# A change to a kernel

A Trainium2 kernel in raw Bass. Each change is traced through the code before it is run; then its result is given, and at the end why.

## The inputs

From the reference program:

~~~python
D_MODEL = 1024
BATCH = 1
SEQ = 256
DEPTH = 2
N_MIXERS = 2
N_NSA_LAYERS = (DEPTH + N_MIXERS - 1) // N_MIXERS
N_SSD_LAYERS = DEPTH // N_MIXERS
NSA_HEADS = 16
NSA_HEAD_DIM = 64
NSA_KV_GROUPS = 4
NSA_HEADS_PER_GROUP = NSA_HEADS // NSA_KV_GROUPS
COMP_BLOCK = 32
COMP_STRIDE = 16
COMP_HIDDEN = 256
SEL_BLOCK = 64
N_SELECT = 16
N_LOCAL_BLOCKS = 2
WINDOW = 512
N_BRANCHES = 3
WIN_Q_BLOCK = 128
SEL_Q_BLOCK = 16
NSA_Q_DIM = NSA_HEADS * NSA_HEAD_DIM
NSA_KV_DIM = NSA_KV_GROUPS * NSA_HEAD_DIM
NSA_PROJ_DIM = NSA_Q_DIM + 2 * N_BRANCHES * NSA_KV_DIM + NSA_HEADS * N_BRANCHES
SSD_EXPAND = 2
SSD_D_INNER = SSD_EXPAND * D_MODEL
SSD_HEAD_DIM = 64
SSD_HEADS = SSD_D_INNER // SSD_HEAD_DIM
SSD_GROUPS = 4
SSD_STATE = 128
SSD_CONV = 4
SSD_CHUNK = 128
SSD_CONV_DIM = SSD_D_INNER + 2 * SSD_GROUPS * SSD_STATE
SSD_PROJ_DIM = SSD_D_INNER + SSD_CONV_DIM + SSD_HEADS
FFN_HIDDEN = 2816
FFN_CONV = 3
RMS_EPS = 1e-6
NEG_INF = -1e30
SEL_FORCE = 1e9
DEPTH_2 = 1
CHUNK = 64
def setup_inputs(seed=0):
    out = dict(first_inputs(seed))
    for name, value in second_inputs(seed + 1).items():
        if name != "x":
            out[name + "_2"] = value
    return out
def setup_inputs(seed=0):
    import zlib
    import numpy as np
    out = dict(_drawn_inputs(seed))
    spreads = {}
    factors = {'ssd_conv_b': 2.93,
     'ssd_d': 3.053,
     'mem_norm_2': 35.19,
     'norm_pre_mix_2': 3.568,
     'norm_post_mix_2': 6.568,
     'norm_pre_ffn_2': 14.532,
     'norm_post_ffn_2': 91.483,
     'gdn_out_norm_2': 75.183}
    for name, (base, spread) in spreads.items():
        noise = np.random.default_rng([zlib.crc32(name.encode()), seed]).standard_normal(out[name].shape)
        drawn = base * np.exp(spread * noise) if base else spread * noise
        out[name] = __import__('jax').numpy.asarray(drawn.astype(out[name].dtype))
    for name, factor in factors.items():
        out[name] = (out[name] * factor).astype(out[name].dtype)
    return out
~~~

## The kernel

This version passes the check below. Parts that the changes do not touch are left out, as marked.

~~~python
import numpy as np
import concourse.bass as bass
from concourse import mybir
from contextlib import ExitStack
PROJ = [(hp, n) for hp in range(4) for n in range(4 - hp // 2)] + [(2, 3), (3, 3)]
def _plan():
    p = []
    def add(name, k0, nk, *cols):
        p.append((name, k0, nk, cols))
    def nsa_kv(i):
        add("nsa_in", 0, 8, (1024 + 256 * i, 256))
    for i in range(4):
# ... lines 13 to 111 left out
    def up(self, sem, *event, by=1):
        self.n[sem] = self.n.get(sem, 0) + by
        self.made[(sem, *event)] = self.n[sem]
        return self.handles(sem), by
    def at(self, sem, *event):
        return self.handles(sem), self.made.get((sem, *event), 1)
# ... lines 118 to 120 left out
    def then_inc(self, sem, by):
        return self
    def wait_ge(self, sem, value):
        return self
# ... lines 125 to 131 left out
    def wait_ge(self, sem, value):
        if self.seen.get(id(sem), 0) < value:
            self.seen[id(sem)] = value
            self.e.wait_ge(sem, value)
# ... lines 136 to 158 left out
class Split:
    def __init__(self, piece, ends):
        self.piece, self.ends, self.p = piece, ends, 0
    def one(self):
        if self.p < self.ends[-1]:
            self.piece(self.p)
            self.p += 1
    def to(self, chunk):
        while self.p < self.ends[min(chunk, len(self.ends) - 1)]:
            self.one()
def walk(order, streams, split):
    for c in order:
        if c == "T":
            split.one()
# ... lines 173 to 177 left out
def run(steps):
    for _ in steps:
        pass
PW, NRAW, NHL, AHEAD = 1024, 3, 4, 3
def build(nc, wall, x_d, mem_d, cols_d, rows_d, masks_d, neg_d, out_d):
# ... lines 183 to 186 left out
    ACTF = mybir.ActivationFunctionType
# ... lines 188 to 197 left out
    ENDS = np.cumsum([-(-n // PW) for n in sizes]).tolist()
    root = ExitStack()
    with root:
# ... lines 201 to 208 left out
        def up(sem, *event, by=1):
            return counts[0].up(sem, *event, by=by)
        def at(sem, *event):
            return counts[0].at(sem, *event)
# ... lines 213 to 217 left out
        banks = [root.enter_context(nc.psum_tensor(f"bank{i}", [128, 512], f32)) for i in range(8)]
# ... lines 219 to 231 left out
        xT = [sb([128, 8, 256], f32r, name="xT") for _ in range(2)]
# ... lines 233 to 235 left out
        xs = sb([128, 1024], name="xs")
        grow2 = sb([128, 1024], name="grow2")
        gains = (grow, grow2)
        ident, tri, tri64, blk64 = (masks[:, 128 * i:128 * i + 128] for i in range(4))
# ... lines 240 to 283 left out
        oT = [[x[:, :, 128 * t:128 * t + 128] for x in xT] for t in range(2)]
# ... lines 285 to 313 left out
        xde = xs[:, 0:512]
        y1 = xs[:, 512:1024]
# ... lines 316 to 350 left out
        DT = xs[:, :].rearrange("p (h t n) -> p h t n", h=8, t=2)
# ... lines 352 to 365 left out
        def wof(i):
            return [w[i % NHL][:, 0:sizes[i]].rearrange("p (k n) -> p k n", k=plan[i][2]) for w in (whi, wlo)]
        def low_on(i):
            return "pool.low" if i in POOL_LOW else "dve.low"
        def sp_load(e, i):
            if i >= NRAW:
                j = i - NRAW
                e.wait_ge(*at("act.high", ENDS[j] - 1))
                e.wait_ge(*at(low_on(j), ENDS[j] - 1))
            src = wall[offs[i]:offs[i] + 128 * sizes[i]].rearrange("(p n) -> p n", p=128)
            e.dma_start(raw[i % NRAW][:, 0:sizes[i]], src).then_inc(*up(f"raw{i % NRAW}", i, by=16))
        def act_high(e, p):
# ... lines 378 to 381 left out
            e.activation(whi[i % NHL][:, o:o + w], raw[i % NRAW][:, o:o + w], ACTF.Copy).then_inc(*up("act.high", p))
        def dve_low(e, p):
# ... lines 384 to 386 left out
            e.wait_ge(*at("act.high", p))
            e.tensor_tensor(wlo[i % NHL][:, o:o + w], raw[i % NRAW][:, o:o + w], whi[i % NHL][:, o:o + w],
                            SUB).then_inc(*up("dve.low", p))
        def pool_low(e, p):
# ... lines 391 to 393 left out
            e.wait_ge(*at("act.high", p))
            e.tensor_tensor(wlo[i % NHL][:, o:o + w], raw[i % NRAW][:, o:o + w], whi[i % NHL][:, o:o + w],
                            SUB).then_inc(*up("pool.low", p))
        def pe_three(e, out, a, b, start, stop):
            e.matmul(out, a[1], b[0], start=start, stop=False)
            e.matmul(out, a[0], b[1], start=False, stop=False)
            return e.matmul(out, a[0], b[0], start=False, stop=stop)
        def pe_ready(e, i):
            e.wait_ge(*at(low_on(i), ENDS[i] - 1))
        def pe_fm(e, i, bank, layer=None):
            pe_ready(e, i)
            w = wof(i)
            for m in range(2):
                for k in range(8):
                    if layer is not None and m == 0 and k % 4 == 0:
                        pe_input(e, layer, 1, k // 4)
                    t = pe_three(e, banks[bank][:, 256 * m:256 * m + 256], [v[:, k, 128 * m:128 * m + 128] for v in w],
                                 [x[:, k, :] for x in xT], k == 0, k == 7)
                if m == 0:
                    yield
            t.then_inc(*up("pe.proj", i))
        def pe_tm(e, i, bank, n, layer=None):
            pe_ready(e, i)
            w = wof(i)
            for s in range(2):
                if layer is not None:
                    pe_input(e, layer, s, 1)
                for k in range(8):
                    t = pe_three(e, banks[bank][:, 256 * s:256 * s + n], [x[:, k, 128 * s:128 * s + 128] for x in xT],
# ... lines 423 to 426 left out
        def pe_few(e, i, bank, n, layer=None):
            pe_ready(e, i)
            w = wof(i)
            for k in range(8):
                if layer is not None and k % 4 == 0:
                    pe_input(e, layer, 1, k // 4)
                r = pe_three(e, banks[bank][0:n, 0:256], [v[:, k, :] for v in w], [x[:, k, :] for x in xT], k == 0, k == 7)
            r.then_inc(*up("pe.proj", i))
        def pe_few_turn(e, src, bank, n):
            for t in range(2):
                r = e.matmul(banks[bank][:, 256 * t:256 * t + n], src[0:n, 128 * t:128 * t + 128], masks[0:n, 0:n],
                             start=True, stop=True)
            return r
        def pe_down(e, t, i, src, ks, base, start, stop, k0=0):
            pe_ready(e, i)
            w = wof(i)
            for n in range(2):
                for kk in range(2):
                    k = ks[kk]
                    d = pe_three(e, banks[base + n][:, :], [a[:, k, 128 * t:128 * t + 128] for a in src],
# ... lines 447 to 449 left out
            d.then_inc(*(up("pe.proj", i) if t else up("pe.proj", i, "first")))
        def act_gain(e, i, name):
            e.dma_start(gains[i][:, :], rowsrc(name)).then_inc(*up(f"gain{i}", name, by=16))
        def xs_of(k, t):
            return xs1 if t and k != 4 else xs
# ... lines 455 to 467 left out
        def dve_add_norm(e, a, t, gain, done):
            rv = rr[:, 2 * t:2 * t + 1]
            mp = halves(xs1 if t else xs)
# ... lines 471 to 495 left out
        def act_norm_sums(e, k, t, src, ready):
            if "act.norm" in counts[0].n:
                e.wait_ge(*last("act.norm"))
            for n in range(2):
                e.wait_ge(*at(*ready[n]))
                e.activation(sqj[:, 512 * n:512 * n + 512], src[:, 512 * n:512 * n + 512], ACTF.Square, scale=1.0 / 32,
# ... lines 502 to 509 left out
        def dve_norm_gain(e, k, t, n, src, gain, ready, turned=None):
# ... lines 511 to 514 left out
            e.tensor_tensor(halves(xs_of(k, t))[n], halves(src)[n], grow2[:, 512 * n:512 * n + 512], MUL).then_inc(
                *up("dve.norm", "y", k, t, n))
        def dve_norm_scale(e, k, t):
            e.wait_ge(*at("pool.norm", "sum", k, t))
            for n, v in enumerate(halves(xs_of(k, t))):
                e.wait_ge(*at("dve.norm", "y", k, t, n))
                e.tensor_scalar(v, v, rr[:, 2 * t + 1:2 * t + 2], None, MUL).then_inc(*up("dve.norm", "xs", k, t, n))
        def dve_norm(e, k, t, src, gain, ready, turned=None):
            dve_norm_gain(e, k, t, 0, src, gain, ready, turned)
            dve_norm_sums(e, k, t)
            dve_norm_gain(e, k, t, 1, src, gain, ready, turned)
# ... lines 526 to 528 left out
        def pe_norm_turn(e, k, t):
            for n in range(2):
                e.wait_ge(*at("dve.norm", "xs", k, t, n))
                for j in range(4):
                    c = 4 * n + j
                    r = e.transpose(tl(turn_bank(k, t, n), j), tl(xs_of(k, t), c), ident)
# ... lines 535 to 537 left out
        def act_norm_high(e, k, t, ns=range(2)):
            for n in ns:
                e.wait_ge(*at("pe.norm", k, t, n))
                e.activation(xT[0][:, 4 * n:4 * n + 4, 128 * t:128 * t + 128], four(turn_bank(k, t, n)),
                             ACTF.Copy).then_inc(*up("act.norm", "high", k, t, n))
        def dve_norm_low(e, k, t, ns=range(2)):
            for n in ns:
                hi, lo = [x[:, 4 * n:4 * n + 4, 128 * t:128 * t + 128] for x in xT]
                e.wait_ge(*at("act.norm", "high", k, t, n))
                e.tensor_tensor(lo, four(turn_bank(k, t, n)), hi, SUB).then_inc(*up("dve.norm", "low", k, t, n))
        def pe_input(e, k, t, n):
            e.wait_ge(*at("dve.norm", "low", k, t, n))
        def hready(a, t):
            return [("dve.norm", "h", a, t, n) for n in range(2)]
        def act_boundary(e, split, a, k, done, upto, early=0):
            for t in range(2):
                act_add_norm(e, a, t, done[t])
                for _ in range(early * t):
                    split.one()
                act_norm_sums(e, k, t, h[:, t, :], hready(a, t))
                if not early * t:
                    split.one()
                act_norm_high(e, k, t)
            split.to(upto)
        def dve_boundary(e, split, a, k, gain, gain2, done, upto, early=0, late=0):
            for t in range(2):
                if t:
                    for _ in range(early):
                        split.one()
                dve_add_norm(e, a, t, gain, done[t])
                dve_norm(e, k, t, h[:, t, :], gain2, hready(a, t))
                for _ in range(late * t):
                    split.one()
                dve_norm_low(e, k, t)
            split.to(upto)
# ... lines 573 to 576 left out
        def pe_busy(e, bank, n):
            for _ in range(n):
                e.matmul(banks[bank][:, 0:350], identb[:, :], negb[:, 0:350], start=True, stop=True)
        def pe_boundary(e, k, a=None):
            pe_norm_turn(e, k, 0)
# ... lines 582 to 602 stand in the diff
                            e.wait_ge(*at("dve.ffn", "tap", f, j - 4, s, 2, 1))
                        elif s == 0:
# ... lines 605 to 611 stand in the diff
                if mid:
                    mid(g)
                for t in range(2):
                    for j in held:
                        e.wait_ge(*at("dve.ffn", "low", f, j))
                        pe_down(e, t, c + j, gT, (2 * j, 2 * j + 1), 2 * t, j == 0, j == 10)
        def act_tap(e, f, j, s, dst):
            b = banks[ffn_banks(j)[s]][:, :].rearrange("p (m n) -> p m n", m=2)
            d = dst[:, :].rearrange("p (m n) -> p m n", m=2)
            e.wait_ge(*at("pe.proj", F_UP[f] + 2 * j + s))
# ... lines 622 to 627 left out
        def dve_tap(e, f, j, s, dst):
            b = banks[ffn_banks(j)[s]][:, :].rearrange("p (m n) -> p m n", m=2)
            d = dst[:, :].rearrange("p (m n) -> p m n", m=2)
# ... lines 631 to 636 left out
                    e.scalar_tensor_tensor(d[:, m, z:256], b[:, m, 0:256 - z], col(CONV[f], c + 2 - z), d[:, m, z:256], MUL,
                                           ADD).then_inc(*up("dve.ffn", "tap", f, j, s, z, m))
        def act_ffn(e, split, f, mid=None):
# ... lines 640 to 646 stand in the diff
                if CONV[f]:
                    act_tap(e, f, j, 1, cg[u])
                    e.wait_ge(*at("dve.ffn", "tap", f, j, 1, 2, 1))
# ... lines 650 to 657 left out
                e.activation(f2(gT[0][:, 2 * j:2 * j + 2, :]), pr[u][:, :], ACTF.Copy).then_inc(
                    *up("act.ffn", "high", f, j))
            for g, held in enumerate(down_groups()):
                if mid:
                    mid(g)
                for n, j in enumerate(held):
                    split.to(F_DOWN[f] + j + min(AHEAD, NHL - 1 - n))
        def dve_ffn(e, split, f, mid=None):
            c = F_UP[f]
            for j in range(11):
                u = j % 2
                split.to(c + 2 * j + AHEAD)
                if CONV[f]:
                    dve_tap(e, f, j, 0, cv[u])
                split.to(c + 2 * j + 1 + AHEAD)
# ... lines 673 to 684 left out
                e.wait_ge(*at("act.ffn", "high", f, j))
                e.tensor_tensor(f2(gT[1][:, 2 * j:2 * j + 2, :]), pr[u][:, :], f2(gT[0][:, 2 * j:2 * j + 2, :]),
                                SUB).then_inc(*up("dve.ffn", "low", f, j))
            for g, held in enumerate(down_groups()):
                if mid:
                    mid(g)
                for n, j in enumerate(held):
                    split.to(F_DOWN[f] + j + min(AHEAD, NHL - 1 - n))
        def ffn_done(f):
            return [(F_DOWN[f] + 10, "first"), (F_DOWN[f] + 10,)]
        C_OUT = at_mat["nsa_out"]
# ... lines 696 to 709 left out
        def pe_first(e):
            w = wof(0)
            out = [banks[0][:, 256 * m:256 * m + 256] for m in range(2)]
            for n in range(2):
                e.wait_ge(*at("act.high", n))
                for t in range(2):
                    e.wait_ge(*at("act.norm", "high", 0, t, n))
                for m in range(2):
                    for k in range(4 * n, 4 * n + 4):
                        e.matmul(out[m], w[0][:, k, 128 * m:128 * m + 128], xT[0][:, k, :], start=(m, k) == (0, 0), stop=False)
            for n in range(2):
                e.wait_ge(*at("dve.low", n))
                pe_input(e, 0, 1, n)
                for m in range(2):
                    for k in range(4 * n, 4 * n + 4):
                        e.matmul(out[m], w[1][:, k, 128 * m:128 * m + 128], xT[0][:, k, :], start=False, stop=False)
                        r = e.matmul(out[m], w[0][:, k, 128 * m:128 * m + 128], xT[1][:, k, :], start=False,
                                     stop=(m, k) == (1, 7))
            r.then_inc(*up("pe.proj", 0))
        def pe_nsa_in(e):
            pe_first(e)
            run(pe_fm(e, 1, 1))
            run(pe_fm(e, 2, 2))
            run(pe_tm(e, 3, 3, 256))
            e.wait_ge(*at("dve.norm", "low", 0, 0, 0))
            pe_few(e, 4, 4, 48)
            for c4 in range(2):
                e.wait_ge(*at("dve.nsa", "tx", c4))
                q = pe_fm(e, QC[c4], QB[c4])
# ... lines 739 to 742 left out
                run(q)
        def act_nsa_in(e, split):
            for kv in range(2):
                split.to(kv + AHEAD)
                act_shift(e, kv)
            split.to(4 + AHEAD)
            e.wait_ge(*at("pe.proj", 4))
            e.activation(aP[0][0:48, 0:256], banks[4][0:48, 0:256], ACTF.Sigmoid).then_inc(*up("act.nsa", "sigmoid"))
            for c4 in range(2):
                split.to(5 + c4 + AHEAD)
                if c4 == 0:
                    e.wait_ge(*at("pe.nsa", "gates"))
                    e.activation(gates[:, :, :].rearrange("p t (b h) -> p t b h", b=3),
                                 banks[4][:, :].rearrange("p (t n) -> p t n", t=2)[:, :, 0:48].rearrange(
                                     "p t (h b) -> p t b h", b=3), ACTF.Copy).then_inc(*up("act.nsa", "gates"))
                act_q(e, c4)
        def act_q(e, c4):
            e.wait_ge(*at("pe.proj", QC[c4]))
            e.activation(f2(qT[:, 2 * c4:2 * c4 + 2, :]), banks[QB[c4]][:, :], ACTF.Copy, scale=0.125).then_inc(
# ... lines 762 to 770 left out
        def dve_nsa_in(e, split):
            for kv in range(2):
                split.to(kv + AHEAD)
                e.wait_ge(*at("pe.proj", kv))
                e.tensor_copy(Tx[:, 512 * kv:512 * kv + 512], banks[kv][:, :]).then_inc(*up("dve.nsa", "tx", kv))
            split.to(2 + AHEAD)
            dve_k(e, 0)
            split.to(3 + AHEAD)
            dve_v(e, 0)
            split.to(6 + AHEAD)
# ... lines 781 to 866 left out
        def pe_turn(e, n):
            k, W = heads_of(n)
            e.wait_ge(*at("dve.att", "scale", n))
            for kb in range(W // 128):
                for i in range(k):
                    r = e.transpose(tl(wbank(n), kb * k + i), tl(aP[place(n)], i * (W // 128) + kb), ident)
            r.then_inc(*up("pe.att", "turn", n))
        def act_turned(e, n):
            if copies(n) == "act.att":
# ... lines 876 to 878 left out
                e.activation(aPT[n % NPT][:, :], wbank(n)[:, :], ACTF.Copy).then_inc(*up("act.att", "turned", n))
# ... lines 880 to 909 left out
        def act_close(e, t):
            e.wait_ge(*at("pe.proj", KV[1][0] + 1))
            for a in range(2):
                e.wait_ge(*at("pe.att", "close", t, a))
                e.activation(oT[t][0][:, 4 * a:4 * a + 4, :], four(banks[6 + a]), ACTF.Copy).then_inc(
# ... lines 915 to 946 left out
        def pe_hidden(e, kv):
# ... lines 948 to 950 left out
            for c2 in range(2):
                yield
                i = C_CMP[kv] + c2
                pe_ready(e, i)
                w = wof(i)
# ... lines 956 to 958 left out
                for k in range(8):
                    j = 8 * c2 + k
                    r = pe_three(e, hb, [x[:, 60 * j:60 * j + 128] for x in X], [v[:, k, :] for v in w], j == 0, j == 15)
# ... lines 962 to 996 left out
        def act_hidden(e, kv):
# ... lines 998 to 1001 left out
            e.activation(X[0][:, 0:960], Xf, ACTF.Copy).then_inc(*up("act.cmp", "high", kv))
# ... lines 1003 to 1010 left out
            e.activation(hid[:, :], banks[0][0:60, 0:256], ACTF.Copy).then_inc(*up("act.cmp", "hid", kv))
# ... lines 1012 to 1020 left out
        def dve_hidden(e, kv):
# ... lines 1022 to 1027 left out
            e.wait_ge(*at("act.cmp", "high", kv))
# ... lines 1029 to 1051 left out
            if kv == 0:
                e.wait_ge(*at("pool.nsa", "kcz"))
                for par in range(2):
                    src = banks[0][64 * par:64 * par + 64, 0:60].rearrange("p (g c) -> p g c", g=4)[:, par::2, :]
                    e.tensor_copy(kcz[64 * par:64 * par + 64, par::2, :], src).then_inc(*up("dve.cmp", "kc", par))
# ... lines 1057 to 1061 left out
        def pool_hidden(e, kv):
# ... lines 1063 to 1068 left out
            for g in range(4):
                src = D2[kv][:, g, :].rearrange("p (c j e) -> p c j e", c=16, e=2)[:, :, :, 0]
                for hf in range(2):
                    r = e.tensor_tensor(xf[:, g, :, 8 * hf:8 * hf + 8], src[:, hf:hf + 15, :],
# ... lines 1073 to 1076 left out
        def pe_cmp_tile(e, t):
# ... lines 1078 to 1096 left out
            for a in range(2):
                r = e.transpose(banks[t][0:120, 128 * a:128 * a + 128], cp[:, t, 120 * a:120 * a + 120], ident)
# ... lines 1099 to 1101 left out
        def act_cmp_tile(e, t):
# ... lines 1103 to 1111 left out
            e.activation(cpT[:, t, :], banks[t][0:120, 0:256], ACTF.Copy).then_inc(*up("act.cmp", "turned", t))
# ... lines 1113 to 1224 left out
        def act_conv(e, sem, key, dst, bank, tile0, cname, stride, bias):
# ... lines 1226 to 1234 left out
        def dve_conv_tap(e, asem, sem, key, s, dst, bank, tile0, cname, stride):
# ... lines 1236 to 1244 left out
        def act_silu(e, asem, sem, key, dst, u):
            e.wait_ge(*at(sem, "tap", *key, 3, 1))
            e.activation(cvt[u], dst, ACTF.Tanh).then_inc(*up(asem, "tanh", *key))
        def dve_silu(e, asem, sem, key, dst, u):
            e.wait_ge(*at(asem, "tanh", *key))
            e.scalar_tensor_tensor(dst, cvt[u], 1.0, dst, ADD, MUL).then_inc(*up(sem, "silu", *key))
        def dve_soft_a(e, sem, dst, src, bias_row, n, sc):
            e.tensor_tensor(dst, src, bias_row.unsqueeze(1).to_broadcast([128, 2, n]), ADD).then_inc(*up(sem, "soft", 0))
            e.wait_ge(*last(sem))
            e.tensor_scalar(sc, dst, -1.0, None, MUL).then_inc(*up(sem, "soft", 1))
            e.wait_ge(*last(sem))
            e.tensor_tensor(sc, sc, dst, ALU.min).then_inc(*up(sem, "soft", 2))
# ... lines 1257 to 1261 left out
        def dve_soft_b(e, asem, sem, dst, sc):
            e.wait_ge(*at(asem, "soft", 1))
            e.scalar_tensor_tensor(dst, dst, 0.0, sc, ALU.max, ADD).then_inc(*up(sem, "soft", 3))
        C_S = at_mat["ssd_in"]
        C_DT = C_S + 1
        C_SO = at_mat["ssd_out"]
# ... lines 1268 to 1277 left out
        def pe_ssd_first(e):
# ... lines 1279 to 1284 left out
            for k in range(8):
                if k % 4 == 0:
                    e.wait_ge(*at("act.high", ENDS[C_S + 1] + k // 4))
# ... lines 1288 to 1295 left out
            pe_few_turn(e, xs, 3, 32).then_inc(*up("pe.ssd", "dt"))
# ... lines 1297 to 1311 left out
        def act_ssd_first(e, split):
# ... lines 1313 to 1315 left out
            e.activation(xs[0:32, 0:256], banks[3][0:32, 0:256], ACTF.Copy).then_inc(*up("act.ssd", "dt"))
# ... lines 1317 to 1321 left out
            e.activation(part[0], banks[7][0:96, 0:256], ACTF.Copy).then_inc(*up("act.ssd", "part", 0))
# ... lines 1323 to 1327 left out
            e.activation(part[1], rest[0], ACTF.Copy).then_inc(*up("act.ssd", "part", 1))
# ... lines 1329 to 1392 left out
        def act_ssd_conv(e, g, n):
            dst, bank, tiles = sconv(g, n)
# ... lines 1395 to 1419 left out
        def dve_ssd_conv(e, g, n):
            dst, bank, tiles = sconv(g, n)
# ... lines 1422 to 1428 left out
        def dve_z(e, g, i):
            dst = zs2[g % 2][:, :, 256 * i:256 * i + 256]
# ... lines 1431 to 1471 left out
        def pe_ssd_scan(e, g):
            xc, bcn = xc2[g % 2], bcn2[g % 2]
            for t in range(2):
# ... lines 1475 to 1490 left out
                if t == 0:
                    e.transpose(b6[:, 0:128], bcn[:, 0, 0:128], ident).then_inc(*up("pe.scan", "B", g))
# ... lines 1493 to 1518 left out
        def act_ssd_scan(e, g):
# ... lines 1520 to 1522 left out
            for t in range(2):
                yield
                if t == 0:
# ... lines 1526 to 1528 left out
                    e.activation(Bt[:, :], banks[6][:, 0:128], ACTF.Copy).then_inc(*up("act.scan", "Bt", g))
                yield
                if t == 0:
                    e.wait_ge(*at("pe.scan", "state", g))
                    e.wait_ge(*(at("pe.scan", "inter", g - 1) if g else at("pool.ssd", "segs", 1, 2)))
                    e.activation(stT[:, :], banks[5][:, :], ACTF.Copy).then_inc(*up("act.scan", "state", g))
# ... lines 1535 to 1545 left out
            for t in range(2):
# ... lines 1547 to 1550 left out
                r.then_inc(*up("act.scan", "high", g, t))
            yield
        def dve_ssd_scan(e, g):
# ... lines 1554 to 1584 left out
                    e.tensor_tensor(yy[t][:, :], yy[t][:, :], y1, ADD).then_inc(*up("dve.scan", "both", g))
# ... lines 1586 to 1598 left out
            for t in range(2):
                e.wait_ge(*at("act.scan", "high", g, t))
# ... lines 1601 to 1646 left out
        C_GO = at_mat["out2"]
# ... lines 1648 to 1706 left out
        def act_mem_turned(e, n):
# ... lines 1708 to 1710 left out
            e.activation(mPT[n % 2][:, :], banks[4 + n % 2][:, :], ACTF.Copy).then_inc(*up("act.mem", "turned", n))
# ... lines 1712 to 1757 left out
        def act_mem_end(e):
            for t in range(2):
                e.wait_ge(*at("pe.mem", "y", t))
                e.activation(ygT[0][:, 8:12, 128 * t:128 * t + 128], four(banks[4 + t]), ACTF.Copy).then_inc(
                    *up("act.mem", "high", t))
        def dve_mem_end(e):
            for t in range(2):
                e.wait_ge(*at("act.mem", "high", t))
# ... lines 1766 to 1769 left out
        def pe_gdn_in(e):
# ... lines 1771 to 1778 left out
            for i in range(2):
                q = pe_fm(e, C_G + 1 + i, 2 + i)
                next(q)
                if i == 0:
                    e.wait_ge(*at("act.gdn", "gates"))
                    pe_few_turn(e, xs, 0, 16).then_inc(*up("pe.gdn", "gates"))
# ... lines 1785 to 1803 left out
        def act_gdn_in(e, split, done):
# ... lines 1805 to 1817 left out
            e.activation(xs[0:16, 0:256], banks[0][0:16, 0:256], ACTF.Copy).then_inc(*up("act.gdn", "gates"))
# ... lines 1819 to 1822 left out
            for i in range(2):
                split.to(C_G + 1 + i + AHEAD)
                e.wait_ge(*at("pe.proj", C_G + 1 + i))
                e.activation(f2(qmT[:, 2 * i:2 * i + 2, :]), banks[2 + i][:, :], ACTF.Copy).then_inc(*up("act.gdn", "qm", i))
# ... lines 1827 to 1833 left out
            for n in range(2):
                e.wait_ge(*at("dve.gdn", "decay", n))
                e.activation(xs[:, 512 * n:512 * n + 512], xs[:, 512 * n:512 * n + 512], ACTF.Exp).then_inc(
                    *up("act.gdn", "decay", n))
        def dve_gdn_in(e, split, done):
# ... lines 1839 to 1847 left out
            for i in range(2):
                split.to(C_M + i + AHEAD)
                e.wait_ge(*at("pe.proj", C_M + i))
                e.tensor_copy(f2(kmT[:, 2 * i:2 * i + 2, :]), banks[4 + i][:, :]).then_inc(*up("dve.gdn", "km", i))
            for i in range(2):
                split.to(C_M + 2 + i + AHEAD)
# ... lines 1854 to 1859 left out
            split.to(C_G + AHEAD)
# ... lines 1861 to 1869 left out
            split.to(C_G + 2 + AHEAD)
# ... lines 1871 to 1888 left out
        def pj(hp, n):
            return PROJ.index((hp, n))
# ... lines 1891 to 1897 left out
        def pe_gproj(e, j):
# ... lines 1899 to 1903 left out
            yield from (pe_fm(e, C_G + 3 + j, j % 2) if n < 3 else pe_tm(e, C_G + 3 + j, j % 2, 256))
            for _ in range(5 if n < 3 else 2):
                yield
        def act_gproj(e, j):
# ... lines 1908 to 1916 left out
            if n < 3:
# ... lines 1918 to 1921 left out
                act_silu(e, "act.gproj", "dve.gproj", (j,), conv_of(j)[0], CONVS.index(j) % 2)
# ... lines 1923 to 1926 left out
        def dve_gproj(e, j):
# ... lines 1928 to 1930 left out
            if n < 3:
# ... lines 1932 to 1934 left out
                dve_silu(e, "act.gproj", "dve.gproj", (j,), conv_of(j)[0], CONVS.index(j) % 2)
            else:
                dst = zt2[hp % 2][:, :, :]
                e.wait_ge(*at("act.gproj", "z", hp))
                e.scalar_tensor_tensor(dst, dst, 1.0, banks[j % 2][:, :].rearrange("p (t n) -> p t n", t=2), ADD,
# ... lines 1940 to 1959 left out
        def pe_chain(e, hp):
# ... lines 1961 to 1970 left out
            for x, i, t in X:
                r = e.transpose(w512(B)[:, x, :], kT[:, i, 128 * t:128 * t + 128], ident)
# ... lines 1973 to 1997 left out
            for x, i, t in X:
                r = e.transpose(w512(B)[:, x, :], vT[:, i, 128 * t:128 * t + 128], ident)
# ... lines 2000 to 2003 left out
            for x, i, t in X:
                for p0 in both:
                    r = e.matmul(w64(half_bank(A, 0))[p0:p0 + 64, x, :], Ct[0][p0:p0 + 64, x, :],
                                     ident[p0:p0 + 64, p0:p0 + 64], start=True, stop=True)
# ... lines 2008 to 2081 left out
            for x, i, t in X:
                r = e.transpose(w512(B)[:, x, :], vn[:, x, :], ident)
            r.then_inc(*up(pe, "turn", hp))
            yield
        def act_chain(e, hp):
# ... lines 2087 to 2099 left out
            for x in range(4):
                i, t = x // 2, x % 2
                r = e.activation(c["kbg"][:, x, :], w512(B)[:, x, :], ACTF.Copy, scale=eG[:, t, 2 * hp + i:2 * hp + i + 1])
# ... lines 2103 to 2108 left out
            for x in range(4):
                r = e.activation(c["vb"][:, x, :], w512(B)[:, x, :], ACTF.Copy, scale=c["sk"][:, x:x + 1])
# ... lines 2111 to 2113 left out
            for l in range(1, 6):
# ... lines 2115 to 2117 left out
                e.activation(c["Ym"], w64(half_bank(A, 0)), ACTF.Copy).then_inc(*up(act, "Y", hp, l))
# ... lines 2119 to 2121 left out
            e.activation(c["vn"][:, :, :], w512(A), ACTF.Copy).then_inc(*up(act, "vn", hp))
# ... lines 2123 to 2133 left out
            e.activation(ygT[0][:, 2 * hp:2 * hp + 2, :], B[:, :].rearrange("p (h n) -> p h n", h=2), ACTF.Copy,
                         scale=col("gon", 0)).then_inc(*up(act, "high", hp))
            yield
        def dve_chain(e, hp):
# ... lines 2138 to 2207 left out
                        e.tensor_copy(S, A[:, 0:256].rearrange("p (h d) -> p h d", h=2)).then_inc(*up(dve, "S", hp, n))
# ... lines 2209 to 2222 left out
            e.wait_ge(*at(act, "high", hp))
# ... lines 2224 to 2274 left out
        def pe_gdn_out(e, c, ts):
            ks = GKS[c]
            for t in ts:
# ... lines 2278 to 2284 left out
                pe_down(e, t, C_GO + c, ygT, ks, 2 * t, c == 0, c == 5)
                yield
        def fill(proj, down):
# ... lines 2288 to 2291 left out
        NSA_ORDER = {
            "pe": (
                "scbbbbbctttcccbbbbbsssbtccbbbbbbcttttbbbbbsssbsssbbcccvbbbbbbbttttvbbbbbsssttttsssvsssvttttvtttssstvssst"
# ... lines 2295 to 2304 stand in the diff
        SSD_ORDER = {
            "pe": (
                "bbbbbbbabbbbbbbabbbbbbbbbbbaabbbbbbababbbbbaaaaabbbaabaabbbbbbaaaabbbbbbaabaabbbbbaabaaabbaaaabbaaaabbbb"
# ... lines 2308 to 2358 left out
        def scalar(e):
            split = Split(lambda p: act_high(e, p), ENDS)
            e.dma_start(ident, masks_d[:, 0:128]).then_inc(*up("ident", by=16))
# ... lines 2362 to 2367 left out
            split.one()
            act_norm_high(e, 0, 1)
            split.to(2)
# ... lines 2371 to 2374 left out
            act_gain(e, 1, "g_ffn0")
            walk(NSA_ORDER["act"], {"s": scoring(nothing, lambda n: act_exp(e, n)),
                             "t": turning(nothing, lambda n: act_turned(e, n)),
                             "v": valuing(nothing, lambda t: act_close(e, t), four_steps()),
# ... lines 2379 to 2386 stand in the diff
            e.wait_ge(*at("dve.norm", "y", 1, 1, 1))
            act_gain(e, 1, "g_ssd")
            act_ffn(e, split, 0)
            act_boundary(e, split, 1, 2, ffn_done(0), C_S + 2, 2)
            act_ssd_first(e, split)
            e.wait_ge(*at("dve.norm", "mp", 1, 1, 0))
            act_gain(e, 0, "p_ssd")
            e.wait_ge(*at("dve.norm", "y", 2, 1, 1))
            act_gain(e, 1, "g_ffn1")
# ... lines 2396 to 2402 stand in the diff
            act_gain(e, 1, "g_mem")
            e.wait_ge(*at("pe.norm", 3, 1, 1))
            e.dma_start(memx[:, :, :], mem_d.rearrange("(t p) d -> p t d", p=128)).then_inc(*up("mem", by=16))
            act_ffn(e, split, 1, lambda g: act_mem_rows(e, g))
            act_gdn_in(e, split, ffn_done(1))
            e.wait_ge(*at("dve.norm", "mp", 3, 1, 0))
            act_gain(e, 0, "p_gdn")
            e.wait_ge(*at("dve.norm", "y", 5, 1, 1))
            act_gain(e, 1, "g_ffn2")
            walk(GDN_ORDER["act"], {**{s: chains(i, lambda hp: act_chain(e, hp)) for i, s in enumerate("ab")},
# ... lines 2413 to 2419 stand in the diff
            for t in range(2):
                act_add_norm(e, 5, t, ffn_done(2)[t])
        def vector(e):
            split = Split(lambda p: dve_low(e, p), ENDS)
# ... lines 2424 to 2431 left out
            split.one()
            dve_norm_low(e, 0, 1)
            split.to(2)
            e.wait_ge(*at("negf"))
            e.tensor_copy(negb[:, :], negf[:, 0:negf_w - 1]).then_inc(*up("dve.const", "negb"))
            e.wait_ge(*at("ident"))
            e.tensor_copy(identb[:, :], ident).then_inc(*up("dve.const", "identb"))
            e.memset(valid[:, :], 1.0).then_inc(*up("dve.const", "one"))
            e.wait_ge(*at("dve.const", "one"))
# ... lines 2441 to 2450 left out
                             "t": turning(lambda n: dve_scale(e, n), lambda n: dve_turned(e, n)),
                             "v": valuing(nothing, lambda t: dve_close(e, t), four_steps()),
                             "b": dve_nsa_cmp(e), "c": dve_nsa_side(e)}, split)
# ... lines 2454 to 2459 stand in the diff
            dve_ssd_first(e, split)
# ... lines 2461 to 2467 stand in the diff
                             "c": fill(lambda j: dve_gproj(e, j), no_steps),
# ... lines 2469 to 2475 stand in the diff
        def gpsimd(e):
            split = Split(lambda p: pool_low(e, p), ENDS)
            e.memset(nhalf[:, :], -0.5).then_inc(*up("pool.const", "nhalf"))
# ... lines 2479 to 2485 left out
            split.to(C_OUT + 3 + AHEAD)
# ... lines 2487 to 2489 left out
            split.to(C_S + 4)
            pool_ssd_parts(e)
            walk(SSD_ORDER["pool"], {"a": scans(no_seg, lambda g: pool_ssd_scan(e, g)), "b": iter(())}, split)
            split.to(C_SO + 7 + AHEAD)
# ... lines 2494 to 2496 left out
            split.to(C_G + 2 + AHEAD)
# ... lines 2498 to 2502 left out
        def tensor(e):
            split = Split(lambda p: None, ENDS)
            e.wait_ge(*at("ident"))
            for _ in range(16):
                e.matmul(banks[0][:, 0:128], ident, ident, start=True, stop=True)
            pe_boundary(e, 0)
            for _ in range(8):
                e.matmul(banks[0][:, 0:128], ident, ident, start=True, stop=True)
# ... lines 2511 to 2513 left out
            walk(NSA_ORDER["pe"], {"s": scoring(lambda m: pe_scores(e, m), nothing),
                             "t": turning(nothing, lambda n: pe_turn(e, n)),
                             "v": valuing(lambda m: pe_values(e, m), lambda t: pe_close(e, t), pe_nsa_down(e, 1, 2)),
# ... lines 2517 to 2525 stand in the diff
                             "b": projs(lambda g: pe_ssd_proj(e, g), lambda c, ts: pe_ssd_down(e, c, ts))}, split)
            e.wait_ge(*at("dve.scan", "low", 3, 1))
            for t, c in ((0, 6), (0, 7), (1, 5), (1, 6), (1, 7)):
                pe_down(e, t, C_SO + c, ysT, (2 * c, 2 * c + 1), 2 * t, False, c == 7)
# ... lines 2530 to 2532 left out
            walk(GDN_ORDER["pe"], {**{s: chains(i, lambda hp: pe_chain(e, hp)) for i, s in enumerate("ab")},
                             "c": fill(lambda j: pe_gproj(e, j), lambda c, ts: pe_gdn_out(e, c, ts)),
                             "p": first_pair(lambda j: pe_gproj(e, j)),
                             "m": mem_attention(lambda n: pe_mem_scores(e, n), lambda n: pe_mem_turn(e, n), lambda n: pe_mem_values(e, n), lambda: pe_mem_end(e))}, split)
            run(pe_gdn_out(e, 5, (0,)))
            for c in (3, 4, 5):
                run(pe_gdn_out(e, c, (1,)))
# ... lines 2540 to 2561 left out
def kernel(**inputs):
# ... lines 2563 to 2593 left out
    rows = {"p_nsa": ng[0, 1], "p_ffn0": ng[0, 3], "p_ssd": ng[1, 1], "p_ffn1": ng[1, 3],
            "p_gdn": a["norm_post_mix_2"][0], "p_ffn2": a["norm_post_ffn_2"][0], "dtb": a["ssd_dt_bias"][0],
            "g_nsa": ng[0, 0], "g_ffn0": ng[0, 2], "g_ssd": ng[1, 0], "g_ffn1": ng[1, 2], "g_mem": a["mem_norm_2"],
            "g_gdn": a["norm_pre_mix_2"][0], "g_ffn2": a["norm_pre_ffn_2"][0],
# ... lines 2598 to 2609 left out
~~~

## The check

Each version is built for the chip and then run in the instruction-level simulator with its race detector on. The run must end, and the outputs must be finite and agree with the reference within bounds. A version can fail by a data race, a semaphore race, a deadlock, NaN or inf, wrong values, a read of memory that it has not written, or a refusal by the build. The simulator fills memory that was never written with NaN and refuses most reads of bytes that still belong to an earlier tile. The race detector takes semaphore waits and drains, with what follows from them, as order. Queue order serves between TensorE's matmuls and transposes, except in the row-tile case below; on another engine it does not order a compute instruction's write after an earlier compute instruction's read, whatever the distance. It also counts as data races, when nothing orders them, two engines on one PSUM bank and 32-partition quadrant, reads included; two matmuls from different row tiles of one tiling mode into one bank and quadrant; and two Pool instructions in which different Q7 cores both read or both write the same 16 partitions, the cores being counted from each operand's start partition. A wait on an engine's compute instruction covers its earlier compute instructions. Most reads of SBUF or PSUM bytes last written under another tensor's name are refused, padding included.

## Change 1, to the kernel above

~~~diff
--- before.py
+++ after.py
@@ -582,21 +582,70 @@
             if a is not None:
                 e.wait_ge(*at("dve.norm", "mp", a, 0, 0))
                 e.wait_ge(*at("act.norm", "add", a, 0, 1))
-                pe_busy(e, 0, 39)
+                pe_fill_first(e, FFN_AT.index(k), k)
+                pe_busy(e, 0, 6)
             pe_norm_turn(e, k, 1)
             if a is not None:
                 pe_busy(e, 0, 3)
         F_UP = [at_mat[f"up{f}"] for f in range(3)]
         F_DOWN = [at_mat[f"down{f}"] for f in range(3)]
+        FFN_AT = (1, 3, 6)
         CONV = ("fc0", "fc1", None)
         HOLD = 3
+        def fill_of(s, t):
+            return banks[4 + s][:, 256 * t:256 * t + 256], xs[:, 512 * s + 256 * t:512 * s + 256 * t + 256]
+        def pe_fill_first(e, f, k):
+            c = F_UP[f]
+            pe_ready(e, c)
+            pe_input(e, k, 0, 1)
+            w = wof(c)
+            for n in range(8):
+                r = pe_three(e, fill_of(0, 0)[0], [x[:, n, 0:128] for x in xT], [v[:, n, :] for v in w], n == 0, n == 7)
+            r.then_inc(*up("pe.fill", f, 0, 0))
+            w = wof(c + 1)
+            for n in range(8):
+                if n % 4 == 0:
+                    e.wait_ge(*at("act.high", ENDS[c] + n // 4))
+                e.matmul(fill_of(1, 0)[0], xT[1][:, n, 0:128], w[0][:, n, :], start=n == 0, stop=False)
+                e.matmul(fill_of(1, 0)[0], xT[0][:, n, 0:128], w[0][:, n, :], start=False, stop=False)
+        def pe_fill_rest(e, f, k):
+            c = F_UP[f]
+            w = wof(c)
+            for n in range(8):
+                if n % 4 == 0:
+                    pe_input(e, k, 1, n // 4)
+                r = pe_three(e, fill_of(0, 1)[0], [x[:, n, 128:256] for x in xT], [v[:, n, :] for v in w], n == 0, n == 7)
+            r.then_inc(*up("pe.fill", f, 0, 1))
+            pe_ready(e, c + 1)
+            w = wof(c + 1)
+            for n in range(8):
+                r = e.matmul(fill_of(1, 0)[0], xT[0][:, n, 0:128], w[1][:, n, :], start=False, stop=n == 7)
+            r.then_inc(*up("pe.fill", f, 1, 0))
+            for n in range(8):
+                r = pe_three(e, fill_of(1, 1)[0], [x[:, n, 128:256] for x in xT], [v[:, n, :] for v in w], n == 0, n == 7)
+            r.then_inc(*up("pe.fill", f, 1, 1))
+            pe_fill_turn(e, f, 0)
+        def pe_fill_turn(e, f, s):
+            for t in range(2):
+                e.wait_ge(*at("act.fill", f, s, t))
+                for m in range(2):
+                    o = 256 * m + 128 * t
+                    r = e.transpose(banks[s][:, o:o + 128], fill_of(s, t)[1][:, 128 * m:128 * m + 128], ident)
+            r.then_inc(*up("pe.proj", F_UP[f] + s))
+        def act_fill(e, f, s):
+            for t in range(2):
+                e.wait_ge(*at("pe.norm", FFN_AT[f], 0, 1))
+                e.wait_ge(*at("pe.fill", f, s, t))
+                src, dst = fill_of(s, t)
+                e.activation(dst, src, ACTF.Copy).then_inc(*up("act.fill", f, s, t))
         def ffn_banks(j):
             return (2 * j) % 8, (2 * j + 1) % 8
         def down_groups():
             return [[c] for c in range(11 - HOLD)] + [list(range(11 - HOLD, 11))]
         def pe_ffn(e, f, k, mid=None):
             c = F_UP[f]
-            for j in range(11):
+            pe_fill_rest(e, f, k)
+            for j in range(1, 11):
                 for s, b in enumerate(ffn_banks(j)):
                     if j >= 4:
                         if CONV[f]:
@@ -605,7 +654,9 @@
                             e.wait_ge(*at("act.ffn", "silu", f, j - 4))
                         else:
                             e.wait_ge(*at("dve.ffn", "prod", f, j - 4))
-                    run(pe_fm(e, c + 2 * j + s, b, None if j or s else k))
+                    run(pe_fm(e, c + 2 * j + s, b))
+                    if (j, s) == (1, 0):
+                        pe_fill_turn(e, f, 1)
             c = F_DOWN[f]
             e.wait_ge(*at("dve.ffn", "prod", f, 9))
             for g, held in enumerate(down_groups()):
@@ -640,7 +691,12 @@
             c = F_UP[f]
             for j in range(11):
                 u = j % 2
+                if j == 0:
+                    split.to(c + 2)
+                    act_fill(e, f, 0)
                 split.to(c + 2 * j + AHEAD)
+                if j == 0:
+                    act_fill(e, f, 1)
                 if CONV[f]:
                     act_tap(e, f, j, 0, cv[u])
                 split.to(c + 2 * j + 1 + AHEAD)
@@ -2295,10 +2351,10 @@
                 "tttvsssttttvsssttttvsssttttvttttvcccvttttcvvcvvvcccvTTTTTTTTTTTTTTTTTTbss"),
             "act": (
                 "TssbbsTTTTTcccTbbbbTbbbbbbbbcccsssTtttbbbbbbTttttTTbbbbbTTssbbsTsssbbbbTbbbTTbbbbttttttttssssssttttsstvv"
-                "vvvtttstsssttttsssttttsssttttsssttttttttsssttttvvvvvvvvvcccccccccccccvvvv"),
+                "vvvtttstsssttttsssttttsssttttsssttttttttsssttttvvvvvvvvvccccccccccccTTcvvvv"),
             "dve": (
                 "sssbbbTTtTTTTbbbbbbTTbtssbbbbbttstTbbbbtbbcccccccccttbTbbTsssbbssTsbbcccttbbbbbttbbttsssttsssttsstttstvv"
-                "vvvsssttttsssttttsssttttsssttttttttssTTsTttttTTTvvvvvvvvvcccccccbbbttvvvv"),
+                "vvvsssttttsssttttsssttttsssttttttttssTTsTttttTTTvvvvvvvvvccccccTTcbbbttvvvv"),
             "pool": (
                 "bbbbbbbbbbbbbcccccccccccccccccccTTTTTTTTTTTTTTTTTTbbbbbbbbbbbbbbbbbbbbbbbbb"),
         }
@@ -2379,8 +2435,8 @@
                              "b": act_nsa_cmp(e), "c": act_nsa_side(e)}, split)
             split.to(C_OUT + 4)
             act_add_norm(e, 0, 1, (C_OUT + 3,))
+            split.to(C_OUT + 5)
             act_norm_sums(e, 1, 1, h[:, 1, :], hready(0, 1))
-            split.one()
             act_norm_high(e, 1, 1)
             e.wait_ge(*at("dve.norm", "mp", 0, 1, 0))
             act_gain(e, 0, "p_ffn0")
@@ -2396,7 +2452,7 @@
             walk(SSD_ORDER["act"], {"a": scans(lambda g, t: act_seg(e, g, t), lambda g: act_ssd_scan(e, g)),
                              "b": projs(lambda g: act_ssd_proj(e, g), no_steps)}, split)
             split.to(C_SO + 8)
-            act_boundary(e, split, 2, 3, [(C_SO + 7, "first"), (C_SO + 7,)], C_SO + 7 + AHEAD)
+            act_boundary(e, split, 2, 3, [(C_SO + 7, "first"), (C_SO + 7,)], C_SO + 7 + AHEAD, 1)
             e.wait_ge(*at("dve.norm", "mp", 2, 1, 0))
             act_gain(e, 0, "p_ffn1")
             e.wait_ge(*at("dve.norm", "y", 3, 1, 1))
@@ -2413,7 +2469,7 @@
                              "c": fill(lambda j: act_gproj(e, j), no_steps),
                              "p": first_pair(lambda j: act_gproj(e, j)),
                              "m": mem_attention(lambda n: act_mem_exp(e, n), lambda n: n % 2 or act_mem_turned(e, n), nothing, lambda: act_mem_end(e))}, split)
-            act_boundary(e, split, 4, 6, [(C_GO + 5, "first"), (C_GO + 5,)], C_GO + 5 + AHEAD)
+            act_boundary(e, split, 4, 6, [(C_GO + 5, "first"), (C_GO + 5,)], C_GO + 5 + AHEAD, 1)
             e.wait_ge(*at("dve.norm", "mp", 4, 1, 0))
             act_gain(e, 0, "p_ffn2")
             act_ffn(e, split, 2)
@@ -2454,6 +2510,7 @@
             split.to(C_OUT + 4)
             dve_add_norm(e, 0, 1, "p_nsa", (C_OUT + 3,))
             dve_norm(e, 1, 1, h[:, 1, :], "g_ffn0", hready(0, 1))
+            split.one()
             dve_norm_low(e, 1, 1)
             dve_ffn(e, split, 0)
             dve_boundary(e, split, 1, 2, "p_ffn0", "g_ssd", ffn_done(0), C_S + 2, 1, 1)
@@ -2461,7 +2518,7 @@
             walk(SSD_ORDER["dve"], {"a": scans(no_seg, lambda g: dve_ssd_scan(e, g)),
                              "b": projs(lambda g: dve_ssd_proj(e, g), no_steps)}, split)
             split.to(C_SO + 8)
-            dve_boundary(e, split, 2, 3, "p_ssd", "g_ffn1", [(C_SO + 7, "first"), (C_SO + 7,)], C_SO + 7 + AHEAD)
+            dve_boundary(e, split, 2, 3, "p_ssd", "g_ffn1", [(C_SO + 7, "first"), (C_SO + 7,)], C_SO + 7 + AHEAD, 0, 1)
             dve_ffn(e, split, 1, lambda g: dve_mem_rows(e, g))
             dve_gdn_in(e, split, ffn_done(1))
             walk(GDN_ORDER["dve"], {**{s: chains(i, lambda hp: dve_chain(e, hp)) for i, s in enumerate("ab")},
@@ -2469,7 +2526,7 @@
                              "p": first_pair(lambda j: dve_gproj(e, j)),
                              "m": mem_attention(lambda n: dve_mem_max(e, n), lambda n: n % 2 and dve_mem_turned(e, n), lambda n: dve_mem_out(e, n), lambda: dve_mem_end(e))}, split)
             e.wait_ge(*at("dve.chain1", "low", 3))
-            dve_boundary(e, split, 4, 6, "p_gdn", "g_ffn2", [(C_GO + 5, "first"), (C_GO + 5,)], C_GO + 5 + AHEAD)
+            dve_boundary(e, split, 4, 6, "p_gdn", "g_ffn2", [(C_GO + 5, "first"), (C_GO + 5,)], C_GO + 5 + AHEAD, 0, 1)
             dve_ffn(e, split, 2)
             for t in range(2):
                 dve_add_norm(e, 5, t, "p_ffn2", ffn_done(2)[t])
@@ -2517,9 +2574,10 @@
                              "b": pe_nsa_cmp(e), "c": pe_nsa_side(e)}, split)
             for n in (NU - 2, NU - 1):
                 e.wait_ge(*at(copies(n), "turned", n))
-            pe_busy(e, 4, 39)
+            pe_fill_first(e, 0, 1)
+            pe_busy(e, 0, 6)
             pe_norm_turn(e, 1, 1)
-            pe_busy(e, 4, 3)
+            pe_busy(e, 0, 3)
             pe_ffn(e, 0, 1)
             pe_ssd_first(e)
             walk(SSD_ORDER["pe"], {"a": scans(lambda g, t: pe_seg(e, g, t), lambda g: pe_ssd_scan(e, g)),
~~~

### Trace

1. Hunks in order.
- pe_boundary: 39 filler matmuls become `pe_fill_first` plus 6 fillers on bank 0.
- New `fill_of`, `pe_fill_first`, `pe_fill_rest`, `pe_fill_turn`, `act_fill`: banks 4 and 5, halves of 256 columns; staging in `xs`; semaphores "pe.fill" and "act.fill"; turned results into banks 0 and 1.
- pe_ffn: j = 0 goes through the fill path, and the turn of s = 1 follows chunk c+2.
- act_ffn: `split.to(c + 2)`, `act_fill` 0, `split.to(c + 3)`, `act_fill` 1.
- NSA_ORDER: two extra "T" for act and for dve.
- scalar: `split.to(C_OUT + 5)` before the sums; `early` = 1 on boundaries 3 and 6.
- vector: one extra piece before `dve_norm_low(e, 1, 1)`; `late` = 1 on boundaries 3 and 6.
- tensor: `pe_fill_first(e, 0, 1)`, and fillers move from bank 4 to bank 0.

2. Shapes. In `pe_fill_first` the stationary operand is `x[:, n, 0:128]` of xT, 128 by 128, and the moving operand is `v[:, n, :]`, the 256 columns of a chunk. The output is [128, 256] fp32, half a bank, token-major. Eight contraction blocks of three matmuls give hi·lo, lo·hi and hi·hi, as `pe_three` does. `pe_fill_turn` transposes columns 128m of the staged tile to `o = 256 * m + 128 * t`, which is the layout `pe_fm` leaves in `banks[b]`. The values are placed correctly.

3. Accumulation in bank 5: does another start clear the open group (1,0)? `pe_fill_first` issues hi-weight products with `start=n == 0`, leaving the group open. `pe_fill_rest` first runs group (0,1), which is in bank 4, and then resumes (1,0) with `start=False`. The fillers are in bank 0. `turn_bank(k, 1, n)` is in left-out lines, so whether the t = 1 norm turns use bank 5 cannot be shown. Among printed lines the group stays intact, and (1,1) starts only after (1,0) has stopped.

4. Can the fill's weight waits be met before the t = 1 turn? For f = 1, c = C_SO + 8. ACT has done `split.to(C_SO + 8)`, so chunk c is complete. The t = 0 pass of act_boundary takes one piece because `early * t` is 0, and t = 1 takes another before the sums. With chunks of 2048 columns and PW 1024, these are pieces ENDS[c] and ENDS[c]+1, exactly the two that `at("act.high", ENDS[c] + n // 4)` asks for. They precede `act_norm_high(e, k, 1)`, which waits for PE. No cycle arises there. For f = 0, `split.to(C_OUT + 5)` covers both pieces likewise.

5. The proj order: `pe_fill_turn(e, f, 1)` raises "pe.proj" for c+1 after chunk c+2 has raised it. The made-values follow PE program order, so the wait for c+1 is simply a larger count than the wait for c+2. ACT's `act_fill(e, f, 1)` waits only on pe.fill, which PE raises inside `pe_fill_rest`. Within that function, `pe_fill_turn(e, f, 0)` needs `act_fill(e, f, 0)`, issued before `split.to(c + 3)`. No circular wait shows.

6. Staging in xs: is anything still reading it? `xs_of(k, 0)` is xs for k = 1, 3, 6, and its last reads are the t = 0 transposes. `act_fill` closes this with `e.wait_ge(*at("pe.norm", FFN_AT[f], 0, 1))`; the t = 1 rows are in xs1. For the following boundary, dve_add_norm writes xs after a wait on F_DOWN's pe.proj, later on PE than the fill turns.

7. Now bank 4. PE writes columns 0:256 and signals with `r.then_inc(*up("pe.fill", f, 0, 0))`. ACT, at t = 0 of `act_fill(e, f, 0)`, waits for that count and reads `banks[4][:, 0:256]` over all 128 partitions. Meanwhile, `pe_fill_rest` begins with `pe_three(e, fill_of(0, 1)[0], ...)`, writing `banks[4][:, 256:512]` over the same 128 partitions. Does anything order these two?

8. PE's side of the ordering. Before that write PE waits on `pe_input(e, k, 1, n // 4)`, meaning "dve.norm low" (k, 1, n). DVE raised it after `at("act.norm", "high", k, 1, n)`. On ACT, `act_norm_high(e, k, 1)` is in the boundary (or before act_ffn for f = 0), thus earlier than `act_fill`. The extra `late` piece of DVE waits on an act.high piece; for f = 0 and 1 the printed ACT queue has those pieces before act_fill as well. PE's order therefore reaches ACT only up to a point before the read. PE waits on "act.fill" for the first time in `pe_fill_turn`, after all of (0,1), (1,0) and (1,1).

9. ACT's side. Its wait before the t = 0 read is pe.fill (0,0) and pe.norm (k, 0, 1), both earlier on PE than the (0,1) matmuls. `split.to(c + 2)` involves weight pieces whose slots were freed by chunks c-2 and earlier; it cannot wait for (0,1). So the read of bank 4's left half and the write of its right half are unordered both ways. `banks` are [128, 512] fp32, 2 KiB per partition, one whole bank. The Trainium skill's PSUM page says disjoint columns of one bank and quadrant still collide between engines, and the check counts that as a race.

10. Bank 5 repeats it. pe.fill (1,0) releases ACT's read of `banks[5][:, 0:256]`, while PE goes straight on to (1,1) in columns 256:512. PE waits for act.fill (0, ...) only afterwards. Here ACT's `act_fill` 1 comes after act_fill 0, whose t = 1 needs only pe.fill (0,1), so this pair is likewise open.

11. Remaining places. Fillers on bank 0 for f = 0 follow the waits on `copies(n)` turned, and the earlier users of bank 0 lie partly in left-out lines. The extra "T" letters only advance weight pieces. For f = 2, the GDN order strings are left out, so the piece count there stays open.

12. Weighing: values, layout, staging and waits for progress look sound on the printed lines. The bank 4 pair, ACT reading the first half while PE fills the second, has no semaphore path in either direction, and occurs in the first FFN, f = 0, before later users. The forecast is a data race on a PSUM bank, reported there first.

Verdict before the run: it fails with a data race (chance of passing: 6 in 100).

### Result

The version failed with a data race.

~~~text
PsumBankConflict: PSUM bank conflict (core 0): PE WRITE(bank4) and the earlier Activation READ(bank4) both use PSUM bank 4, partitions 0-31, and nothing orders them: the earlier instruction is Activation instruction #185 and engine PE is only synchronized with Activation instructions through #179.
Prior Instruction I-913 : ACT Activation wait:S[pe.fill]>=1 out=[dt.float32@xs26_set:[[1024, 128], [1, 256]]] in=[dt.float32@bank4_set:[[512, 128], [1, 256]], 0, 1, 0] func=ActivationFunctionType.Copy  update:S[act.fill]++1
Current Instruction I-6455 :  PE Matmult wait:S[dve.norm]>=37 out=[dt.float32@bank4_set+256:[[512, 128], [1, 256]]] in=[dt.float32r@whi7_set:[[2048, 128], [1, 256]], dt.float32r@xT22_set+128:[[2048, 128], [1, 128]]] start_tensor_calc=True stop_tensor_calc=False tile_size=(128, 128) tile_position=(0, 0) 
~~~

## Trying a fix

Steps 7 to 9 found this: Activation I-913 reads bank 4 after `pe.fill` 1, PE I-6455 writes bank4+256, and PE is synchronized only through Activation #179, short of #185. Step 10 gives bank 5's twin. Each second-half group needs a wait for the first half's `act.fill`.

~~~diff
--- before.py
+++ after.py
@@ -610,4 +610,5 @@
                 e.matmul(fill_of(1, 0)[0], xT[0][:, n, 0:128], w[0][:, n, :], start=False, stop=False)
         def pe_fill_rest(e, f, k):
+            e.wait_ge(*at("act.fill", f, 0, 0))
             c = F_UP[f]
             w = wof(c)
@@ -622,4 +623,5 @@
                 r = e.matmul(fill_of(1, 0)[0], xT[0][:, n, 0:128], w[1][:, n, :], start=False, stop=n == 7)
             r.then_inc(*up("pe.fill", f, 1, 0))
+            e.wait_ge(*at("act.fill", f, 1, 0))
             for n in range(8):
                 r = pe_three(e, fill_of(1, 1)[0], [x[:, n, 128:256] for x in xT], [v[:, n, :] for v in w], n == 0, n == 7)
~~~

PE now starts (0,1) and (1,1) only after ACT has copied the other half of that bank. ACT needs only earlier `pe.fill`, `pe.norm` and weight pieces through chunk c+3, whose slot chunk c-1 freed, so no cycle shows. Reads of (0,1) meet PE in bank 5 only. The left-out `turn_bank`, slot waits and GDN orders could still hide a second race or a deadlock at f = 2; that risk looks moderate. Chance of passing: 80 in 100.

The patched version passed the check.

The pass bears out that the first `act.fill` wait closes the pair in bank 4, and that the two waits bring no deadlock. Bank 5's wait was not tested alone, and the patched version was not run on a chip. The patch cures the fault and keeps the fill. It gives up the overlap of ACT's first-half copy with PE's second-half matmuls. By the printed lines, raising `pe.fill` once per bank, after both halves, would also order each pair.

## Why change 1 failed

The rule that decides is that two engines may not use one PSUM bank and 32-partition quadrant without order, whichever columns they touch. It comes from the check and from the Trainium skill's page "PSUM — Partial Sum Buffer". Before the change `pe_fm` wrote both halves of a bank and raised "pe.proj" once, after the second, so no reader was released between them.

On a chip. The harm arises where the accesses overlap: the page says disjoint columns of one bank and quadrant raise `PSUM_COLLISION`, with colliding readers mostly getting wrong data. This version was not run on a chip.

The trace in hindsight. The forecast was right, and the message names the pair that it expected. Steps 7 to 9 decided it, and they hold. Step 5's "waits only on pe.fill" passes over the "pe.norm" wait that `act_fill` also prints and that steps 6 and 9 name; PE raises that count earlier, so the conclusion stands. Step 10's pair in bank 5 follows from the same printed lines, though the message does not name it and no run tested it alone. Step 3's doubt over `turn_bank`, step 4's assumed chunk of 2048 columns, and step 11's bank 0 users and GDN piece counts rested on left-out lines. The pass of the patched version, which keeps those lines, settles them for the check only.

To carry over. When one engine's output is split into halves of a PSUM bank and each half is signalled separately, check that no reader of the first half can run while PE writes the second: order must be by bank and quadrant, not by columns.
